# A change to a kernel

A Trainium2 kernel in Tile. Each change is traced through the code before it is run; then its result is given, and at the end why.

## The reference

~~~python
import jax, jax.numpy as jnp
from jax import lax
import numpy as np
D_MODEL = 1024
BATCH = 1
SEQ = 1024
DEPTH = 1
CHUNK = 64
Q_BLOCK = 128
SB_HEADS = 8
SB_HEAD_DIM = 64
SB_WIDTH = SB_HEADS * SB_HEAD_DIM
HG_HEADS = 4
HG_HEAD_DIM = 128
HG_WIDTH = HG_HEADS * HG_HEAD_DIM
N_BRANCH = 2
D_FF = 4 * D_MODEL
IN_COLS = 3 * SB_WIDTH + 4 * HG_WIDTH + N_BRANCH * D_MODEL
EPS = 1e-6
kernel_name = "hybrid_stickbreak_hgrn2_gated_merge"
def rmsnorm(x, g):
    xf = x.astype(jnp.float32)
    y = xf * lax.rsqrt(jnp.mean(xf * xf, axis=-1, keepdims=True) + EPS)
    return y * g.astype(jnp.float32)
def split_heads(t, n_heads):
    b, s, w = t.shape
    return t.reshape(b, s, n_heads, w // n_heads).transpose(0, 2, 1, 3)
def merge_heads(t):
    b, h, s, d = t.shape
    return t.transpose(0, 2, 1, 3).reshape(b, s, h * d)
def stick_breaking_attention(q, k, v):
    b, h, s, dh = q.shape
    nb = s // Q_BLOCK
    scale = dh ** -0.5
    qb = q.reshape(b, h, nb, Q_BLOCK, dh).transpose(2, 0, 1, 3, 4)
    kpos = jnp.arange(s)
    def block(args):
        qi, i = args
        qpos = i * Q_BLOCK + jnp.arange(Q_BLOCK)
        z = jnp.einsum('bhqd,bhkd->bhqk', qi, k) * scale
        mask = kpos[None, :] < qpos[:, None]
        log_beta = jax.nn.log_sigmoid(z)
        log_rem = jnp.where(mask, log_beta - z, 0.0)
        between = lax.cumsum(log_rem, axis=3, reverse=True) - log_rem
        w = jnp.where(mask, jnp.exp(log_beta + between), 0.0)
        return jnp.einsum('bhqk,bhkd->bhqd', w, v)
    out = lax.map(block, (qb, jnp.arange(nb)))
    return out.transpose(1, 2, 0, 3, 4).reshape(b, h, s, dh)
def hgrn2_chunkwise(q, k, v, log_f):
    b, h, s, dk = q.shape
    dv = v.shape[-1]
    nc = s // CHUNK
    def to_chunks(t):
        return t.reshape(b, h, nc, CHUNK, t.shape[-1]).transpose(2, 0, 1, 3, 4)
    qc, kc, vc, gc = to_chunks(q), to_chunks(k), to_chunks(v), to_chunks(log_f)
    causal = jnp.arange(CHUNK)[:, None] >= jnp.arange(CHUNK)[None, :]
    def step(state, inp):
        qi, ki, vi, gi = inp
        bcum = jnp.cumsum(gi, axis=2)
        diff = bcum[:, :, :, None, :] - bcum[:, :, None, :, :]
        decay = jnp.exp(jnp.where(causal[:, :, None], diff, -jnp.inf))
        scores = jnp.einsum('bhtd,bhsd,bhtsd->bhts', qi, ki, decay)
        o = jnp.einsum('bhts,bhse->bhte', scores, vi) \
            + jnp.einsum('bhtd,bhde->bhte', qi * jnp.exp(bcum), state)
        b_last = bcum[:, :, -1:, :]
        k_dec = ki * jnp.exp(b_last - bcum)
        state = jnp.exp(b_last[:, :, 0, :])[..., None] * state \
            + jnp.einsum('bhsd,bhse->bhde', k_dec, vi)
        return state, o
    s0 = jnp.zeros((b, h, dk, dv), jnp.float32)
    _, o = lax.scan(step, s0, (qc, kc, vc, gc))
    return o.transpose(1, 2, 0, 3, 4).reshape(b, h, s, dv)
def hybrid_layer(x, layer, norm1_g, w_in, b_gate, lb_logits, hg_norm_g, w_o_sb, w_o_hg, w_out,
                 norm2_g, w_ff1, w_ff2):
    f32 = jnp.float32
    xn = rmsnorm(x, norm1_g[layer])
    u = xn @ w_in[layer].astype(f32)
    c = np.cumsum([SB_WIDTH, SB_WIDTH, SB_WIDTH, HG_WIDTH, HG_WIDTH, HG_WIDTH, HG_WIDTH, D_MODEL])
    q_sb, k_sb, v_sb, f_raw, i_hg, q_hg, g_hg, gate_sb, gate_hg = jnp.split(u, list(c), axis=-1)
    o_sb = stick_breaking_attention(split_heads(q_sb, SB_HEADS), split_heads(k_sb, SB_HEADS),
                                    split_heads(v_sb, SB_HEADS))
    o_sb = merge_heads(o_sb)
    lb_all = jnp.cumsum(jax.nn.softmax(lb_logits.astype(f32), axis=0), axis=0)
    lb = lb_all[layer]
    sig = jax.nn.sigmoid(f_raw)
    f = lb + (1.0 - lb) * sig
    log_f = jnp.log(f)
    k_hg = (1.0 - lb) * jax.nn.sigmoid(-f_raw)
    o_hg = hgrn2_chunkwise(split_heads(jax.nn.silu(q_hg), HG_HEADS), split_heads(k_hg, HG_HEADS),
                           split_heads(i_hg, HG_HEADS), split_heads(log_f, HG_HEADS))
    o_hg = rmsnorm(o_hg, hg_norm_g[layer].reshape(HG_HEADS, 1, HG_HEAD_DIM))
    o_hg = merge_heads(o_hg) * jax.nn.silu(g_hg)
    bg = b_gate[layer].astype(f32)
    g_a = jax.nn.sigmoid(gate_sb + bg[:D_MODEL])
    g_b = jax.nn.sigmoid(gate_hg + bg[D_MODEL:])
    merged = g_a * (o_sb @ w_o_sb[layer].astype(f32)) + g_b * (o_hg @ w_o_hg[layer].astype(f32))
    h = x.astype(f32) + merged @ w_out[layer].astype(f32)
    hn = rmsnorm(h, norm2_g[layer])
    a = jnp.square(jax.nn.relu(hn @ w_ff1[layer].astype(f32)))
    h = h + a @ w_ff2[layer].astype(f32)
    return h
def setup_inputs(seed: int = 0) -> dict:
    key = jax.random.key(seed)
    ks = jax.random.split(key, 14)
    f32 = jnp.float32
    def nrm(k, shape, fan_in):
        return jax.random.normal(k, shape, f32) * (fan_in ** -0.5)
    return {
        "x": jax.random.normal(ks[0], (BATCH, SEQ, D_MODEL), f32),
        "norm1_g": 1.0 + 0.05 * jax.random.normal(ks[1], (DEPTH, D_MODEL), f32),
        "w_in": nrm(ks[2], (DEPTH, D_MODEL, IN_COLS), D_MODEL),
        "b_gate": 0.05 * jax.random.normal(ks[3], (DEPTH, N_BRANCH * D_MODEL), f32),
        "lb_logits": 0.5 * jax.random.normal(ks[4], (DEPTH + 1, HG_WIDTH), f32),
        "hg_norm_g": 1.0 + 0.05 * jax.random.normal(ks[5], (DEPTH, HG_WIDTH), f32),
        "w_o_sb": nrm(ks[6], (DEPTH, SB_WIDTH, D_MODEL), SB_WIDTH),
        "w_o_hg": nrm(ks[7], (DEPTH, HG_WIDTH, D_MODEL), HG_WIDTH),
        "w_out": nrm(ks[8], (DEPTH, D_MODEL, D_MODEL), D_MODEL),
        "norm2_g": 1.0 + 0.05 * jax.random.normal(ks[9], (DEPTH, D_MODEL), f32),
        "w_ff1": nrm(ks[10], (DEPTH, D_MODEL, D_FF), D_MODEL),
        "w_ff2": nrm(ks[11], (DEPTH, D_FF, D_MODEL), D_FF),
        "final_g": 1.0 + 0.05 * jax.random.normal(ks[12], (D_MODEL,), f32),
    }
def reference(x, norm1_g, w_in, b_gate, lb_logits, hg_norm_g, w_o_sb, w_o_hg, w_out,
              norm2_g, w_ff1, w_ff2, final_g):
    h = x.astype(jnp.float32)
    for layer in range(DEPTH):
        h = hybrid_layer(h, layer, norm1_g, w_in, b_gate, lb_logits, hg_norm_g, w_o_sb, w_o_hg,
                         w_out, norm2_g, w_ff1, w_ff2)
    return rmsnorm(h, final_g).astype(x.dtype)
_drawn_inputs = setup_inputs
def setup_inputs(seed=0):
    import zlib
    import numpy as np
    out = dict(_drawn_inputs(seed))
    spreads = {}
    factors = {'b_gate': 6.422, 'lb_logits': 2.921, 'hg_norm_g': 3.533}
    for name, (base, spread) in spreads.items():
        noise = np.random.default_rng([zlib.crc32(name.encode()), seed]).standard_normal(out[name].shape)
        drawn = base * np.exp(spread * noise) if base else spread * noise
        out[name] = __import__('jax').numpy.asarray(drawn.astype(out[name].dtype))
    for name, factor in factors.items():
        out[name] = (out[name] * factor).astype(out[name].dtype)
    return out
~~~

## The kernel

This version passes the check below. Parts that the changes do not touch are left out, as marked.

~~~python
from collections import deque
from contextlib import ExitStack
import concourse.bass as bass
import concourse.tile as tile
from concourse import mybir
from concourse._compat import with_exitstack
from concourse.masks import make_identity
F32 = mybir.dt.float32
F32R = mybir.dt.float32r
I32 = mybir.dt.int32
U8 = mybir.dt.uint8
AF = mybir.ActivationFunctionType
# ... lines 13 to 16 left out
P = 128
T = 1024
D = 1024
NT = T // P
KT = D // P
# ... lines 22 to 25 left out
NHG = 4
FF = 4096
NG = FF // 512
EPS = 1e-6
C_Q, C_K, C_V = 0, 512, 1024
C_F, C_I, C_QH, C_GH = 1536, 2048, 2560, 3072
C_GA, C_GB = 3584, 4608
# ... lines 33 to 50 left out
):
# ... lines 52 to 54 left out
    W_IN, W_OSB, W_OHG, W_OUT = w_in[0], w_o_sb[0], w_o_hg[0], w_out[0]
# ... lines 56 to 58 left out
    cpool = ctx.enter_context(tc.tile_pool(name="consts", bufs=1))
    small = ctx.enter_context(tc.tile_pool(name="small", bufs=2))
    spool = ctx.enter_context(tc.tile_pool(name="slots", bufs=N_FULL))
    hpool = ctx.enter_context(tc.tile_pool(name="halves", bufs=N_HALF))
    wpool = ctx.enter_context(tc.tile_pool(name="wts", bufs=2))
    psum = ctx.enter_context(tc.tile_pool(name="psum", bufs=8, space=PSUM))
    def slot(name, dt=F32):
        return spool.tile([P, 1024], dt, tag="s", name=name)
# ... lines 67 to 75 left out
    def dram(name, shape):
        return scratch.tile(shape, F32, tag=name, name=name)
# ... lines 78 to 108 left out
    def load(dst, src):
        last_load[0] = after(nc.sync.dma_start(dst, src), last_load[0])
# ... lines 111 to 128 left out
    def mul(out, a, b):
        return nc.vector.tensor_tensor(out=out, in0=a, in1=b, op=ALU.mult)
    def halves():
        return ((i, slice(i * 512, (i + 1) * 512)) for i in range(2))
# ... lines 133 to 136 left out
        for _ in range(n):
# ... lines 138 to 145 left out
    NPR = 44
    prm = cpool.tile([P, NPR], F32, tag="prm", name="prm")
# ... lines 148 to 162 left out
    def turn_vectors(i, j):
        c0, n = (sum(n for _, n in v) for v in (vectors[:i], vectors[i:j]))
# ... lines 165 to 169 left out
    G1, G2, BG, LB0, LB1, HGN = 0, 8, 16, 32, 36, 40
# ... lines 171 to 243 left out
    def norm_transpose(acts, half, b0, n, between=None):
# ... lines 245 to 253 left out
        ahead = 6 if between else 0
# ... lines 255 to 258 left out
        for kt in range(KT):
# ... lines 260 to 267 left out
            in_turn(
                "dve",
                nc.vector.scalar_tensor_tensor(
# ... lines 271 to 274 left out
                    op0=ALU.mult,
# ... lines 276 to 278 left out
    class Quads:
# ... lines 280 to 282 left out
        def part(t, pr, n):
            return t.rearrange("p (k t) -> p k t", k=2)[:, :, pr * P : (pr + n) * P]
        def fill(self, q, b0, src, name):
            for kp in range(KT // 2):
# ... lines 287 to 303 left out
                if q == 0:
                    self.split(1 + kp // 2, kp % 2, self.raw[q, kp], b0, 2)
        def split(self, i, kp, src, pr=0, n=4):
            if (i, kp) not in self.hl:
                self.hl[i, kp] = tuple(slot(f"sq{n_}{i}{kp}", F32R) for n_ in "hl")
            h, l = (self.part(t, pr, n) for t in self.hl[i, kp])
            self.last_lo = hi_lo(h, l, self.part(src, pr, n))
        def sums(self, pr, n, first=True, then=True):
            r = self.raw
            def tt(out, a, b, op):
                after(
                    nc.vector.tensor_tensor(
                        out=self.part(out, pr, n),
                        in0=self.part(a, pr, n),
                        in1=self.part(b, pr, n),
# ... lines 319 to 322 left out
            for kp in range(2):
                if pr == 0 and first:
                    self.s1.append(slot(f"sq1{kp}"))
                if first:
# ... lines 327 to 332 left out
        def sum_form(self, i):
# ... lines 334 to 341 left out
            for kp in range(2):
                self.split(i, kp, src[kp])
        def form(self, i, k, c0=0, n=512):
            h, l = self.hl[i, k // 2]
            c = (k % 2) * 512 + c0
# ... lines 347 to 352 stand in the diff
        def __init__(self, name, pieces, wide=False):
            self.name = name
# ... lines 355 to 358 left out
        def load(self, upto=None):
            self.raw = self.raw or []
            for i, dmas in list(enumerate(self.pieces))[len(self.raw) : upto]:
                if i in self.roomy:
                    r = slot(f"{self.name}r{i}")
                else:
                    r = wpool.tile([P, 1024], F32, tag="raw", name=f"{self.name}r{i}")
                for lo_c, n, src in dmas:
                    kt = src.shape[1]
                    dst = r.rearrange("p (k c) -> p k c", k=kt)
                    load(dst[:, :, lo_c : lo_c + n], src)
                self.raw.append(r)
        def split(self, upto=None):
            self.load(upto)
            self.hl = self.hl or []
            for i, r in list(enumerate(self.raw))[len(self.hl) : upto]:
                if self.wide:
                    h = slot(f"{self.name}h{i}", F32R)
                    l = slot(f"{self.name}l{i}", F32R)
                else:
                    h = wpool.tile([P, 1024], F32R, tag="whi", name=f"{self.name}h{i}")
                    l = wpool.tile([P, 1024], F32R, tag="wlo", name=f"{self.name}l{i}")
                lo = after(after(hi_lo(h, l, r), last_lo[0]), attended[0])
                if self.name == "wf1":
                    after(lo, silu[0])
                self.hl.append((h, l))
    def cols_unit(name, parts):
        dmas, c = [], 0
        for mat, c0, n in parts:
            dmas.append((c, n, mat[:, c0 : c0 + n].rearrange("(k p) c -> p k c", p=P)))
            c += n
        return Unit(name, [dmas])
    class Stream:
# ... lines 392 to 396 left out
        def add(self, units, body):
            self.jobs.append((units, body))
            return len(self.jobs)
        def _start(self):
            units, body = self.jobs[self.pos]
            for u in units:
                u.split()
# ... lines 404 to 406 left out
        def prefetch(self):
            nxt = []
            for us, _ in self.jobs[self.pos + 1 :]:
                nxt += [u for u in us if u.hl is None]
                if len(nxt) >= 2:
# ... lines 412 to 418 stand in the diff
            if self.gen is None:
                if self.pos >= len(self.jobs):
# ... lines 421 to 427 left out
        def advance(self, n, upto):
            for _ in range(n):
                if self.pos >= upto or not self.step():
                    return
        def finish(self, upto):
            while self.pos < upto:
                if not self.step():
                    return
    st = Stream()
    def three(ps, wh, wl, xh, xl, first, last, goes_on=False):
        matmul(ps, wh, xh, start=first, stop=False, skip_group_check=goes_on)
        matmul(ps, wh, xl, start=False, stop=False, skip_group_check=goes_on)
        matmul(ps, wl, xh, start=False, stop=last, skip_group_check=goes_on)
    def proj_half(ps, hl, mov, nk, half, wcol=lambda k: k * P, ts=slice(0, 512)):
# ... lines 442 to 448 left out
    def proj_jobs(group, acts):
        def body():
            for half in range(2):
                for name, unit, ep in group:
                    ps = bank(f"{name}_{half}")
                    yield from proj_half(ps, unit.hl[0], acts.mov, KT, half)
                    ep(ps, half)
        return st.add([u for _, u, _ in group], body)
    def token_steps(name, unit, acts, tbs, epilogue, lo_last=False, n=256):
        pk = 1024 // n
        for tb in tbs:
            ps = bank(f"{name}_{tb}")[:, 0:n]
            for lo in (False, True) if lo_last else (None,):
                for kt in range(KT):
# ... lines 463 to 465 left out
                    if lo is None:
                        three(ps, sh, sl, wh[:, cs], wl[:, cs], kt == 0, kt == KT - 1)
                        if kt < KT - 1 and kt % pk == pk - 1:
                            yield
                    elif lo:
                        matmul(ps, sh, wl[:, cs], start=False, stop=kt == KT - 1)
# ... lines 472 to 478 left out
    def wide_unit(name, mat, c0, n=256):
        rows = 1024 // n * P
        return Unit(
            name,
            [
                [(0, n, mat[r : r + rows, c0 : c0 + n].rearrange("(k p) c -> p k c", p=P))]
# ... lines 485 to 488 left out
    xn = Acts("xn")
    def first_norms(tbs):
# ... lines 491 to 504 left out
        for tb in tbs:
            first = tb == tbs[0]
# ... lines 507 to 529 left out
    def v_epilogue(quad):
        def ep(ps, tb):
# ... lines 532 to 540 left out
    def qk_epilogue(h):
        def ep(ps, half):
# ... lines 543 to 563 left out
    class FirstUnit(Unit):
        def load(self, upto=None):
            if self.raw is None:
                r = wpool.tile([P, 1024], F32, tag="raw", name=f"{self.name}r0")
                dst = r.rearrange("p (k c) -> p k c", k=KT)
                for ks in (slice(0, 4), slice(4, 8)):
                    for c, n, src in self.pieces[0]:
                        load(dst[:, ks, c : c + n], src[:, ks])
                self.raw = [r]
                self.hl = [
                    tuple(
                        wpool.tile([P, 1024], F32R, tag=n, name=f"{self.name}{n}")
                        for n in ("whi", "wlo")
                    )
                ]
        def split(self, part=None):
            if part is None:
                return
            cs = slice(part * 512, (part + 1) * 512)
            (h, l), r = self.hl[0], self.raw[0]
            hi_lo(h[:, cs], l[:, cs], r[:, cs])
    def first_job():
        name, u_qk, ep = qk_item(0)
# ... lines 587 to 603 left out
    j_qk = {0: j_first}
    for h in range(1, NHS):
        j_qk[h] = proj_jobs([qk_item(h)], xn)
# ... lines 607 to 612 left out
    def scores(h, qb):
# ... lines 614 to 618 left out
        for s0 in range(0, nk, step):
# ... lines 620 to 630 left out
            c0, e = int(s0 == 0), m - (s0 + m == nk)
# ... lines 632 to 640 left out
    def weights(h, qb):
# ... lines 642 to 645 left out
        for i, (a, b) in enumerate(parts):
            rr = rm[:, a:b][:, ::-1]
            sc = nc.vector.tensor_tensor_scan(
# ... lines 649 to 701 left out
    def values(h, qc):
# ... lines 703 to 727 left out
        to_come[h] = to_come.get(h, NT // 2) - 1
        if r and to_come[h] == 0:
            od[pair] = dram(f"od{pair}", [P, 1024])
            nc.gpsimd.dma_start(od[pair], osb.pop(pair))
    hg, ohg = {}, {}
    hg_sum, hg_level = [None], [None]
    def hg_slot(h, key, half):
        if half == 0:
            hg[h, key] = slot(f"{key}{h}")
        return hg[h, key][:, half * 512 : (half + 1) * 512]
    def f_epilogue(h):
        def ep(ps, half):
            pp, k = hg_slot(h, "pp", half), hg_slot(h, "k", half)
            nc.scalar.activation(k, ps, AF.Sigmoid, scale=-1.0)
            nc.scalar.activation(pp, ps, AF.Sigmoid)
            nc.vector.tensor_scalar(
                out=k, in0=k, scalar1=oml[:, h : h + 1], scalar2=None, op0=ALU.mult
            )
            nc.vector.tensor_scalar(
                out=pp,
                in0=pp,
                scalar1=oml[:, h : h + 1],
                scalar2=lb[:, h : h + 1],
                op0=ALU.mult,
                op1=ALU.add,
            )
        return ep
    class ByParts(Unit):
        def split(self, upto=None):
            self.load()
            if self.hl is None:
                self.hl = []
            else:
                Unit.split(self, upto)
    u_i = wide_unit("wi", W_IN, C_I, HGW)
    u_i.__class__ = ByParts
    def i_job():
        unit = u_i
        vs = []
        def ep(ps, tb):
            for h in range(NHG):
                if tb == 0:
                    vs.append(slot(f"v{h}"))
                    hg[h, "v"] = vs[h]
# ... lines 772 to 774 left out
        return st.add([unit], lambda: token_steps("pji", unit, xn, range(NT), ep, n=HGW))
    def silu_epilogue(h, key):
        def ep(ps, half):
            t = hg_slot(h, key, half)
# ... lines 779 to 796 stand in the diff
    def make_masks():
        mscr = slot_n("mscr", 4 * P, I32)
# ... lines 799 to 802 left out
        after(nc.vector.tensor_tensor(out=m_gt, in0=m_x, in1=m_s, op=ALU.is_gt), bounded[0])
        after(nc.vector.tensor_scalar(out=m_odd, in0=m_s, scalar1=1, scalar2=None, op0=ALU.bitwise_and), bounded[0])
        nc.vector.tensor_tensor(out=m_x, in0=m_x, in1=m_s, op=ALU.bitwise_xor)
        def add_mask(l, m_if):
# ... lines 807 to 810 left out
            made = nc.vector.scalar_tensor_tensor(
                out=m, in0=m_s, scalar=1.0, in1=m_if, op0=ALU.is_equal, op1=ALU.mult
            )
            masks.append(m)
# ... lines 815 to 817 left out
        mul(m_odd, m_odd, m_gt)
# ... lines 819 to 825 left out
    def hg_levels(h):
        dec, k, q = (hg[h, n] for n in ("pp", "k", "q"))
        sc = hg[h, "sc"] = slot(f"sc{h}")
        def scores_of(name):
            open_block("main")
            banks = []
            for half in range(2):
# ... lines 833 to 836 left out
                banks.append(S)
            return banks
        def pairs_of(name, n, *products):
            t, h_, l_ = (slot_n(f"{name}_{x}", n, d) for x, d in zip("xhl", (F32, F32R, F32R)))
            for (a, b, w), (i, cs) in zip(products, halves()):
                x = mul(t[:, cs].rearrange("p (n c) -> p n c", c=w) if w else t[:, 0:n], a, b)
                after(x, turn_lo[0] if "sd0" in name else None)
            return name, n, h_, l_, x, hi_lo(h_, l_, t)
        def sums_of(pairs):
# ... lines 846 to 848 left out
            for c0 in range(0, n, 512):
                S = bank(f"{name}_{c0}")
                matmul(S, ones, h_[:, c0 : c0 + 512], start=True, stop=False)
                matmul(S, ones, l_[:, c0 : c0 + 512], start=False, stop=True)
                banks.append(S)
# ... lines 854 to 856 left out
        def lay(mask, S, H):
            right = sc.rearrange("p (c n two h) -> p c n two h", c=NT, two=2, h=H)[:, :, :, 1]
# ... lines 859 to 862 left out
        def diagonal(sums, behind=None):
            for i, cs in halves():
                after(mul(chunks(sc[:, cs]), chunks(sums[i]), over_chunks(ident)), behind)
        pairs = pairs_of(f"sd{h}", T, (k, q, 0))
        for _, cs in halves():
            after(mul(q[:, cs], q[:, cs], dec[:, cs]), pairs[4])
        if h == 0:
            u_i.split(1)
        yield
        for l in range(7):
# ... lines 873 to 877 left out
            if l == 0:
# ... lines 879 to 881 left out
                if h == 0:
                    u_i.split(2)
            elif l == 1:
                if h == 0:
                    u_i.split(3)
# ... lines 887 to 892 left out
                if h == 0:
                    u_i.split()
# ... lines 895 to 907 left out
            for half_, cs in halves():
                kv, qv, dv = (blocks_of(t[:, cs], H) for t in (k, q, dec))
                left, right = (dv[:, :, i, H - 1 : H] for i in range(2))
                mul(kv[:, :, 0, :], kv[:, :, 0, :], right.to_broadcast([P, n, H]))
                mul(qv[:, :, 1, :], qv[:, :, 1, :], left.to_broadcast([P, n, H]))
                hg_level[0] = mul(right, right, left)
# ... lines 914 to 922 left out
            elif l == 2:
                for m, S in zip(masks[-2:], sums):
                    lay(m, S, 2)
            if l < 2:
                pass
            elif l < 5:
                for half_, cs in halves():
                    nc.vector.copy_predicated(
                        chunks(sc[:, cs]), over_chunks(masks[l - 1]), chunks(banks[half_])
                    )
            else:
                for i, b in enumerate(blocks):
                    src = S[0:H].rearrange("p (c b t) -> p c b t", c=NT, t=H)[:, :, i, :]
# ... lines 936 to 942 stand in the diff
        open_block("main")
        for half in range(2):
# ... lines 945 to 951 left out
        st.finish(j_i)
        open_block("main")
        for half in range(2):
# ... lines 955 to 959 left out
            for j in range(4 - half):
# ... lines 961 to 965 left out
                else:
                    hg_sum[0] = nc.vector.scalar_tensor_tensor(
# ... lines 968 to 971 left out
                        op0=ALU.mult,
# ... lines 973 to 976 left out
        for half in range(2):
# ... lines 978 to 980 left out
            on = slot_n(f"hon{h}_{half}", 512)
            for j in range(4):
                c = 4 * half + j
                cs, js = slice(c * P, (c + 1) * P), slice(j * P, (j + 1) * P)
                matmul(po[:, js], sc[:, cs], v[:, cs], start=True, stop=c == 0)
                if c:
                    matmul(po[:, js], qh[:, cs], Ss[:, cs], start=False, stop=True)
            for j in range(4):
                js = slice(j * P, (j + 1) * P)
                nc.scalar.activation(on[:, js], po[:, js], AF.Square, accum_out=ssq[:, j : j + 1])
            rstd = inv_rms(ssq, 4, 1.0 / P, f"hn{h}_{half}")
            mul(chunks(on), chunks(po), rstd.unsqueeze(2).to_broadcast([P, 4, P]))
            ons.append(on)
            yield
        for half, cs in halves():
            open_block("main")
            pot = bank(f"pot{h}_{half}")
# ... lines 998 to 1013 stand in the diff
            self.t = {}
        def put(self, i, src, behind=None):
            h, l = slot(f"{self.name}h{i}", F32R), slot(f"{self.name}l{i}", F32R)
            after(hi_lo(h, l, src), behind)
            self.t[i] = (h, l)
# ... lines 1019 to 1022 left out
    a_sb, a_hg = Split("asb"), Split("ahg")
    mgs = Acts("ms")
    def half(name, dt=F32):
        return hpool.tile([P, 512], dt, tag="h", name=name)
    def add(out, a, b):
# ... lines 1028 to 1035 stand in the diff
    fd = {m: [dram(f"fd{m}{kp}", [P, 2, 512]) for kp in range(2)] for m in ("1", "2", "3", "4", "a")}
    def out_block(i, j):
        return W_OUT[i * 512 : (i + 1) * 512, j * 512 : (j + 1) * 512]
# ... lines 1039 to 1045 left out
                    rs = slice(r * P, (r + 1) * P)
                    after(nc.gpsimd.dma_start(tw[i][rs], src[rs], accum_op=op), lastsel[0])
                    yield
# ... lines 1049 to 1055 stand in the diff
        def __init__(self, cb):
            dmas = [
                [(0, P, W_IN[:, gate_cols(w, cb)].rearrange("(k p) c -> p k c", p=P))]
                for w in range(2)
            ]
            super().__init__(f"wga{cb}", dmas)
        def split(self):
            if self.hl is not None:
                return
            self.load()
            ra, rb = self.raw
            h, l = (
                wpool.tile([P, 1024], F32R, tag=t, name=f"{self.name}{t}") for t in ("whi", "wlo")
            )
            hi_lo(h, l, ra)
            sub(rb, ra, rb)
            sub(rb[:, 512:], rb[:, 512:], rb[:, 0:512])
            self.hl = [(h, l)]
        def split_t(self):
            if len(self.hl) == 1:
# ... lines 1076 to 1082 stand in the diff
            wh, wl = u.hl[wt]
            for k in range(4):
                c = (w0 + k) * P
                xh, xl = xn.mov(k0 + k, half_)
                three(
                    ps, wh[:, c : c + P], wl[:, c : c + P], xh, xl, start and k == 0, k == 3, True
                )
                if k % 2 == 1:
                    yield
# ... lines 1092 to 1098 stand in the diff
                load(osb[cb - 3], od[cb - 3])
# ... lines 1100 to 1107 stand in the diff
            add(p14, p1, p4)
            if cb == 3 or cb == KT - 1:
# ... lines 1110 to 1118 stand in the diff
    def load_g1(cb):
        g1r[cb] = half(f"g1r{cb}")
        load(g1r[cb], gd[cb])
    forms, whole = {}, {}
    WAIT = 5
    def whole_input(i, j):
        for kp in range(2):
            h, l = (t.bitcast(F32) for t in xn.t[i, 2 * j + kp])
            nc.gpsimd.dma_start(l, h, accum_op=ALU.add)
            whole[i, j, kp] = l
    def sum_forms():
        raw = whole
        def split(m, kp, src):
            forms[m, kp] = tuple(slot(f"gs{n}{m}{kp}", F32R) for n in "hl")
            hi_lo(*forms[m, kp], src)
# ... lines 1134 to 1137 left out
        for kp in range(2):
# ... lines 1139 to 1145 left out
            split(6, kp, s2[kp])
            yield
        for kp in range(2):
            split(5, kp, s1[kp])
            yield
        for kp in range(2):
            s3 = slot(f"gs3{kp}")
            sub(s3, raw[0, 0, kp], raw[1, 0, kp])
# ... lines 1154 to 1161 stand in the diff
            yield
# ... lines 1163 to 1169 stand in the diff
        def body():
            if cp == 0:
                side.append(sum_forms())
            for j in range(2):
                cb = 2 * cp + j
                if 1 < cb + 1 < KT:
                    load_g1(cb + 1)
                g1 = g1r[cb]
                for i, cs in halves():
# ... lines 1179 to 1181 left out
                    ):
                        next(side[0], None)
                        yield
                    if i == 0:
                        mul(g1, ps, g1)
                        nc.gpsimd.dma_start(yd[cb][:, i, :], g1)
                    else:
                        y = half(f"ys{cb}")
# ... lines 1190 to 1204 stand in the diff
            self.cb = cb
        def load(self):
            cb = self.cb
            self.raw = [
                wpool.tile([P, 1024], F32, tag="raw", name=f"wg{cb}r{i}") for i in range(2)
            ]
            for i, s_, which in ((0, 0, 0), (0, 1, 1), (1, 1, 1)):
                load(
                    self.raw[i][:, s_ * 512 : (s_ + 1) * 512].rearrange("p (k c) -> p k c", k=4),
                    W_IN[i * 512 : (i + 1) * 512, gate_cols(which, cb)].rearrange(
# ... lines 1215 to 1220 stand in the diff
                W_OHG[:, cb * P : (cb + 1) * P].rearrange("(k p) c -> p k c", p=P),
# ... lines 1222 to 1230 stand in the diff
            s0, s1 = slice(0, 512), slice(512, 1024)
            first = behind if self is gates_in[1] else None
            after(sub(r0[:, s0], r0[:, s1], r0[:, s0]), first)
            sub(r1[:, s0], r1[:, s1], r0[:, s0])
            h, l = (
                wpool.tile([P, 1024], F32R, tag=t, name=f"{t}g{cb}") for t in ("whi", "wlo")
            )
            after(hi_lo(h, l, r1), behind)
            self.w = {6: (h[:, s0], l[:, s0]), 3: (h[:, s1], l[:, s1])}
            sub(r0[:, s1], r1[:, s1], r0[:, s1])
# ... lines 1241 to 1246 stand in the diff
        def product(self, i, ps, start):
            open_block("fill")
# ... lines 1249 to 1254 left out
        def hg_product(self, i):
            open_block("fill")
            ps = bank(f"pyh{self.cb}_{i}")
            for _ in proj_half(ps, self.hg, a_hg.mov, 4, i):
# ... lines 1259 to 1265 stand in the diff
            self.u2 = half(f"gu{self.cb}")
            self.u2_sum = add(self.u2, self.p[:, 0:512], self.X)
            while owed_lo:
                after(owed_lo.pop()(), self.u2_sum)
# ... lines 1270 to 1272 left out
        def x7(self):
# ... lines 1274 to 1276 left out
            add(p1, p1, self.X)
            add(p14, p14, self.X)
# ... lines 1279 to 1284 stand in the diff
            mul(p1, p1, ps)
            add(y, y, p1)
            self.out(1, y)
        def y3(self):
            self.product(3, self.Y, False)
# ... lines 1290 to 1295 stand in the diff
            add(y, y, self.u2)
            self.out(0, y)
        def out(self, i, y):
            kp, j = self.cb // 2, self.cb % 2
            if i == 0:
# ... lines 1301 to 1304 left out
                owed_lo.append(lambda: self.late_form(lo_sub(l, y, h), y))
            if self.cb < 4:
                return
            def put(m, t):
                nc.gpsimd.dma_start(fd[m][kp - 2][:, j, :], t)
            a, b = gp[self.cb - 4].y, self.y
            a11, a21, a12, a22 = (t[:, c : c + 512] for t in (a, b) for c in (0, 512))
            if i == 1:
                s1 = half(f"fs1{self.cb}")
                sub(s1, a21, a22)
                put("a", a22)
                sub(a21, a11, a21)
                sub(a11, s1, a11)
                if self.cb == KT - 1:
                    last_form.update({"3": a21, "2": a11})
                else:
                    put("3", a21)
                    put("2", a11)
                put("1", s1)
        def late_form(self, lo, y):
            kp, j = self.cb // 2, self.cb % 2
            if self.cb >= 4:
                add(y, y, gp[self.cb - 4].y[:, 0:512])
# ... lines 1328 to 1335 stand in the diff
            v.y5()
            if n:
                n.split(v.u2_sum)
                n.load_sums()
                if m:
                    m.load()
            else:
# ... lines 1343 to 1352 stand in the diff
    hsrc, hd = {}, {}
    g2b = [None]
    def norm2_token(tb):
# ... lines 1356 to 1359 left out
        for i, cs in enumerate(cuts):
# ... lines 1361 to 1367 left out
            sums.append(ssq)
        r = inv_rms(sums, 1, 1.0 / D, f"n2_{tb}")
        yield
        for cs in cuts:
            turn_dve(
                nc.vector.scalar_tensor_tensor(
                    out=hsrc[tb][:, cs], in0=hres[tb][:, cs], scalar=r, in1=g2b[0][:, cs],
                    op0=ALU.mult, op1=ALU.mult,
                )
            )
        hd[tb] = dram(f"hd{tb}", [P, D])
# ... lines 1379 to 1384 left out
    def out_operands(w=(), m=(), behind=False):
        for n in w:
            out_form[n] = out_unit(n, tw[int(n)] if len(n) == 1 else out_block(int(n[0]) - 1, int(n[1]) - 1))
            out_form[n].split()
        for n in m:
            merged[n] = []
            raw = []
            for kp in range(2):
                if kp and n in last_form:
                    r = half(f"m{n}r{kp}")
                    load(r, fd[n][kp][:, 0])
                else:
                    r = slot(f"m{n}r{kp}")
                    load(r.rearrange("p (k t) -> p k t", k=2), fd[n][kp])
                h, l = slot(f"m{n}h{kp}", F32R), slot(f"m{n}l{kp}", F32R)
                merged[n].append((h, l))
                raw.append((h[:, : r.shape[1]], l[:, : r.shape[1]], r))
# ... lines 1402 to 1404 left out
            def split(raw=raw):
                for h, l, r in raw:
                    hi_lo(h, l, r)
            if behind:
                return split
            split()
# ... lines 1411 to 1497 left out
    class UpPair:
        def __init__(self, j):
            self.j = j
        def load(self):
            self.raw = []
            for i in range(2):
                if self.j < 3:
                    r = slot(f"w1_{self.j}r{i}")
                else:
                    r = wpool.tile([P, 1024], F32, tag="raw", name=f"w1_{self.j}r{i}")
                r = r.rearrange("p (k c) -> p k c", k=4)
                src = W_F1[i * 512 : (i + 1) * 512, self.j * 256 : (self.j + 1) * 256]
                load(r, src.rearrange("(k p) c -> p k c", p=P))
                self.raw.append(r)
        def split(self):
            self.split_b11()
            self.split_b2()
# ... lines 1515 to 1561 left out
        def product(self, i, ps, start, stop=False, c0=0, n=512, ks=range(4)):
# ... lines 1563 to 1569 left out
        def put(self, m, t, n=1):
            dst = ad[self.j // 2][:, m - 1 : m - 1 + n, self.j % 2, :]
            nc.sync.dma_start(dst, t.rearrange("p (m t) -> p m t", m=n))
        def w1(self, c0=0, n=512):
# ... lines 1574 to 1579 left out
        def w2(self, c0=0, n=512, ks=range(4)):
# ... lines 1581 to 1703 left out
        for n, cs in (
            (n, slice(h.start + p * 512 // parts, h.start + (p + 1) * 512 // parts))
            for p in range(parts)
            for n, h in halves()
        ):
# ... lines 1709 to 1734 left out
        for m, b0, b1, _ in GROUPS[gi]:
# ... lines 1736 to 1777 left out
    def down_products(c, tb, m, sh, sl, th, tl, c0=0, n=512, first=0, last=NCH - 1):
# ... lines 1779 to 1781 left out
        ts_, cs = slice(tb * P, (tb + 1) * P), slice(c0, c0 + n)
# ... lines 1783 to 1787 left out
    def land(m, tb, part=slice(0, 512)):
        for q, sign in LANDS[m]:
            h = hres[2 * tb + int(q[0]) - 1]
            c0 = (int(q[1]) - 1) * 512
# ... lines 1792 to 1794 left out
    def mlp_down():
        for i, (gi, c) in enumerate(steps):
# ... lines 1797 to 1807 left out
            else:
                for tb in range(3):
# ... lines 1810 to 1812 left out
                    if tb == 2:
                        y = slot(f"y{NT - 3}")
                        nc.gpsimd.tensor_tensor(
                            out=y[:, 512:1024], in0=hres[NT - 3][:, 512:1024],
                            in1=gfb[0][:, 512:1024], op=ALU.mult,
# ... lines 1818 to 1825 left out
                for part in (slice(0, 256), slice(256, 512)):
                    down_products(c, 3, *ops[i][0], part.start, 256, first=c)
# ... lines 1828 to 1833 left out
            if i < NT - 1:
                for tb in (0, 1) if i == 0 else (i + 1,):
                    hres[tb] = slot(f"hb{tb}")
                    load(hres[tb], hd[in_half(tb)])
            if gi == 1 and c == 0:
                gfb[0] = slot("gf")
                load(gfb[0], final_g.partition_broadcast(P))
            if last and c < 4:
# ... lines 1842 to 1845 left out
                mul(hres[2 * c + 1][:, 0:512], hres[2 * c + 1][:, 0:512], gfb[0][:, 0:512])
# ... lines 1847 to 1849 left out
    u_qk0.load()
    u_v0.roomy = (1,)
    u_v0.load(1)
    load_x(2)
    u_v0.load()
# ... lines 1855 to 1857 left out
    turns["on"] = True
# ... lines 1859 to 1861 left out
    norm_transpose(xn, 0, 0, 2, lambda: keep_warm(1))
    st.advance(4, 1)
    u_v0.split()
    norm1((2, 3))
    st.advance(3, 1)
    norm_transpose(xn, 0, 2, 2)
    st.advance(5, 1)
    norm1(range(4, NT))
    st.advance(4, 1)
    norm_transpose(xn, 1, 0, 4)
    turns["on"] = False
# ... lines 1873 to 1875 left out
    st.advance(11, j_qk[0])
    scores(*items[0])
    weights(*items[0])
# ... lines 1879 to 1885 stand in the diff
    done = 0
    for i, it in enumerate(items):
        if i + 1 < len(items):
            weights(*items[i + 1])
        if i + 2 < len(items):
            st.finish(j_qk[items[min(i + 4, len(items) - 1)][0]])
            scores(*items[i + 2])
# ... lines 1893 to 1899 stand in the diff
            if before:
                values(*before)
        r = turn(*it, between)
        if i == len(items) - 2:
            attended[0] = turn_lo[0]
        if it[1] != NT - 1:
# ... lines 1906 to 1921 stand in the diff
            for g in (lev, tail):
                if next(g, StopIteration) is not StopIteration:
                    going = True
                    owed += FILL[h]
# ... lines 1926 to 1936 stand in the diff
    turns["on"], turns["act"], turns["dve"] = True, None, None
    out_start()
    g2b[0] = slot("g2b")
    load(g2b[0], norm2_g[0].partition_broadcast(P))
# ... lines 1941 to 1944 left out
    def norm_to(tb):
        for _ in sides[tb]:
            pass
    for tb in range(NT):
# ... lines 1949 to 1952 left out
        if tb in (4, 6):
            turns["on"] = tb == 4
            hn.fill(0, tb - 4, hsrc, "hn")
            turns["on"] = True
    turns["on"] = False
    pairs[2].load()
    first[0].w1(0, 256)
    hn.fill(1, 0, hsrc, "hn")
    first[0].w1(256, 256)
    norm_to(NT - 1)
    first[1].w1()
# ... lines 1964 to 1966 left out
    first[0].w2()
    first[1].w2()
    for u in first:
        last_evac[0] = after(u.sum_hi(1), last_evac[0])
    hn.sums(2, 2, then=False)
    first[0].sum_lo(1)
    hn.sum_form(6)
    after(first[1].sum_lo(1), hn.last_lo)
    pairs[2].w1()
    for u in first:
        u.x6()
    first[0].sum_split(0)
    hn.sum_form(5)
    first[1].sum_hi(0)
    after(first[1].sum_lo(0), hn.last_lo)
    for u in first:
        u.y5()
    hn.sum_form(7)
    for u in first:
        u.x7()
    hn.sums(0, 4, first=False)
# ... lines 1988 to 1998 left out
def kernel(**inputs):
# ... lines 2000 to 2006 left out
    for name in _INS:
        a = _np.ascontiguousarray(inputs[name])
        arrays[f"in_{name}_dram"] = a
        args.append(
            nc.dram_tensor(
# ... lines 2012 to 2014 left out
    for i, (shape, dtype) in enumerate(_OUTS):
        dt = _mybir.dt.from_np(_np.dtype(dtype))
        args.append(nc.dram_tensor(f"out_{i}_dram", shape, dt, kind="ExternalOutput").ap())
# ... lines 2018 to 2022 left out
~~~

## The check

Each version is built for the chip and then run in the instruction-level simulator with its race detector on. The run must end, and the outputs must be finite and agree with the reference within bounds. A version can fail by a data race, a semaphore race, a deadlock, NaN or inf, wrong values, a read of memory that it has not written, or a refusal by the build. The simulator fills memory that was never written with NaN and refuses most reads of bytes that still belong to an earlier tile. Tile gives a tile its slot at its first write; tiles of one tag take their slots in the order in which the code first writes them, while other ready work may be reordered; a deadlock over slots is found when the kernel is built.

## Change 1, to the kernel above

~~~diff
--- before.py
+++ after.py
@@ -347,6 +347,7 @@
             return h[:, c : c + n], l[:, c : c + n]
     class Unit:
         late = False
+        ahead = True
         roomy = ()
         def split_t(self):
             pass
@@ -412,7 +413,8 @@
                     break
             if nxt:
                 nxt[0].split()
-                nxt[0].split_t()
+                if nxt[0].ahead:
+                    nxt[0].split_t()
             if len(nxt) > 1:
                 nxt[1].load()
         def step(self):
@@ -779,18 +781,17 @@
             nc.scalar.activation(t, ps, AF.Sigmoid)
             silu[0] = mul(t, ps, t)
         return ep
-    j_hg, j_q = {}, {}
-    def hg_jobs(h):
-        for key, c0, ep in (
-            ("f", C_F, f_epilogue(h)),
-            ("q", C_QH, silu_epilogue(h, "q")),
-            ("g", C_GH, silu_epilogue(h, "g")),
-        ):
-            u = cols_unit(f"w{key}{h}", [(W_IN, c0 + h * P, P)])
-            j_hg[h] = proj_jobs([(f"pj{key}{h}", u, ep)], xn)
-            if key == "q":
-                j_q[h] = j_hg[h]
-    hg_jobs(0)
+    j_f, j_q = {}, {}
+    def f_job(h):
+        u = cols_unit(f"wf{h}", [(W_IN, C_F + h * P, P)])
+        j_f[h] = proj_jobs([(f"pjf{h}", u, f_epilogue(h))], xn)
+    def q_job(h):
+        u = cols_unit(f"wq{h}", [(W_IN, C_QH + h * P, P)])
+        j_q[h] = proj_jobs([(f"pjq{h}", u, silu_epilogue(h, "q"))], xn)
+    for h in range(2):
+        f_job(h)
+        q_job(h)
+    q_job(2)
     ones = cpool.tile([P, P], F32R, tag="ones", name="ones")
     nc.gpsimd.memset(ones.bitcast(F32), 1.0)
     masks = []
@@ -936,7 +937,8 @@
                     nc.scalar.copy(chunks(sc)[b : b + H, :, b + H : b + 2 * H], src)
             yield
     def hg_tail(h):
-        dec, k, q, g, v, sc = (hg.pop((h, n)) for n in ("pp", "k", "q", "g", "v", "sc"))
+        dec, k, q, v, sc = (hg.pop((h, n)) for n in ("pp", "k", "q", "v", "sc"))
+        on_t = slot(f"on{h}")
         fc = small.tile([P, NT], F32, tag="fc", name=f"fc{h}")
         nc.vector.tensor_copy(fc, chunks(dec)[:, :, P - 1])
         kh, qh, ktk, Ss = k, q, dec, k
@@ -998,16 +1000,11 @@
             for j in range(4):
                 js = slice(j * P, (j + 1) * P)
                 transpose(pot[:, js], ons[half][:, js])
-            nc.vector.scalar_tensor_tensor(
-                out=g[:, cs],
-                in0=pot,
-                scalar=prm[:, HGN + h : HGN + h + 1],
-                in1=g[:, cs],
-                op0=ALU.mult,
-                op1=ALU.mult,
+            nc.scalar.activation(
+                on_t[:, cs], pot, AF.Copy, scale=prm[:, HGN + h : HGN + h + 1]
             )
             yield
-        ohg[h] = g
+        ohg[h] = on_t
     class Split:
         def __init__(self, name):
             self.name = name
@@ -1028,8 +1025,9 @@
         return nc.vector.tensor_tensor(out=out, in0=a, in1=b, op=ALU.add)
     def sub(out, a, b):
         return nc.vector.tensor_tensor(out=out, in0=a, in1=b, op=ALU.subtract)
-    pd = [dram(f"pd{cb}", [P, 2, 512]) for cb in range(KT)]
-    gd = [dram(f"gd{cb}", [P, 512]) for cb in range(KT)]
+    NG = KT + 2
+    pd = [dram(f"pd{cb}", [P, 2, 512]) for cb in range(NG)]
+    gd = [dram(f"gd{cb}", [P, 512]) for cb in range(NG)]
     yd = [dram(f"yd{cb}", [P, 2, 512]) for cb in range(KT)]
     tws = dram("tw", [512, 4, 512])
     tw = {i: tws[:, i - 1, :] for i in range(1, 5)}
@@ -1049,7 +1047,10 @@
     def gate_bias(which, cb):
         return prm[:, BG + which * KT + cb : BG + which * KT + cb + 1]
     def gate_cols(which, cb):
-        c0 = (C_GA, C_GB)[which] + cb * P
+        if cb < KT:
+            c0 = (C_GA, C_GB)[which] + cb * P
+        else:
+            c0 = C_GH + (2 * (cb - KT) + which) * P
         return slice(c0, c0 + P)
     class RawUnit(Unit):
         late = True
@@ -1076,7 +1077,8 @@
                 t = slot(f"{self.name}t", F32R)
                 self.hl.append((t[:, 0:512], t[:, 512:]))
                 hi_lo(*self.hl[1], self.raw[1][:, 512:])
-    raw_units = [RawUnit(cb) for cb in range(KT)]
+    raw_units = [RawUnit(cb) for cb in range(NG)]
+    raw_units[KT].ahead = False
     def raw_job(cb):
         u = raw_units[cb]
         def steps_of(ps, wt, w0, half_, k0, start):
@@ -1092,7 +1094,7 @@
         def body():
             p1, p14, g1 = (half(f"{n}_{cb}") for n in ("p1", "p14", "g1"))
             ps, p4 = bank(f"pga{cb}"), bank(f"pgq{cb}")
-            if cb >= 6:
+            if 6 <= cb < KT:
                 load_g1(cb - 6)
             if 3 <= cb < KT - 1:
                 osb[cb - 3] = slot(f"osr{cb}")
@@ -1100,8 +1102,7 @@
             yield from steps_of(ps, 0, 0, 0, 0, True)
             hi_behind[0] = nc.scalar.copy(p1, ps)
             nc.scalar.dma_start(pd[cb][:, 0, :], p1)
-            if cb == 0:
-                u.split_t()
+            u.split_t()
             st.prefetch()
             hi_behind[0] = None
             yield from steps_of(p4, 1, 0, 1, 4, True)
@@ -1110,9 +1111,13 @@
                 whole_input(1, int(cb == KT - 1))
             nc.gpsimd.dma_start(pd[cb][:, 1, :], p14)
             yield from steps_of(ps, 0, 4, 0, 4, False)
-            nc.scalar.activation(g1, ps, AF.Sigmoid, bias=gate_bias(0, cb))
-            (nc.gpsimd if cb < 2 else nc.scalar).dma_start(gd[cb], g1)
-            if cb >= 4:
+            if cb < KT:
+                nc.scalar.activation(g1, ps, AF.Sigmoid, bias=gate_bias(0, cb))
+            else:
+                nc.scalar.activation(g1, ps, AF.Sigmoid)
+                mul(g1, ps, g1)
+            nc.scalar.dma_start(gd[cb], g1)
+            if 4 <= cb < KT:
                 a_sb.put(cb - 4, osb.pop(cb - 4))
         return st.add([u], body)
     side, g1r = [], {}
@@ -1154,8 +1159,8 @@
             yield
             split(7, kp, s3)
             yield
-        gp[0].load()
-        gp[0].load_sums()
+        gates_in[0].load()
+        gates_in[0].load_sums()
         for kp in range(2):
             s4 = slot(f"gs4{kp}")
             sub(s4, raw[0, 1, kp], s2[kp])
@@ -1163,7 +1168,7 @@
             split(3, kp, s4)
             yield
         yield from range(4)
-        gp[0].split()
+        gates_in[0].split()
     def sb_job(cp):
         src = W_OSB[:, cp * 256 : (cp + 1) * 256].rearrange("(k p) c -> p k c", p=P)
         unit = Unit(f"wo0{cp}", [[(0, 256, src)]])
@@ -1190,15 +1195,13 @@
                         nc.scalar.copy(y, ps)
                         nc.scalar.dma_start(yd[cb][:, i, :], y)
         return st.add([unit], body)
-    j_raw = []
-    hg_jobs(1)
+    f_job(2)
     j_i = i_job()
-    j_raw.append(raw_job(0))
-    hg_jobs(2)
-    j_raw.append(raw_job(1))
-    j_raw.append(raw_job(2))
-    hg_jobs(3)
-    j_raw += [raw_job(cb) for cb in range(len(j_raw), KT)]
+    raw_job(KT)
+    f_job(3)
+    raw_job(KT + 1)
+    q_job(3)
+    j_raw = [raw_job(cb) for cb in range(KT)]
     j_sb = [sb_job(cp) for cp in range(4)]
     class GatePair:
         def __init__(self, cb):
@@ -1215,6 +1218,8 @@
                         "(k p) c -> p k c", p=P
                     ),
                 )
+            if cb >= KT:
+                return
             self.wo = half(f"wor{cb}")
             load(
                 self.wo.rearrange("p (k c) -> p k c", k=4),
@@ -1222,9 +1227,13 @@
             )
         def load_sums(self):
             cb = self.cb
-            self.p, self.y = slot(f"pr{cb}"), slot(f"yr{cb}")
-            for t, d in ((self.p, pd), (self.y, yd)):
-                load(t.rearrange("p (k t) -> p k t", k=2), d[cb])
+            self.p = slot(f"pr{cb}")
+            load(self.p.rearrange("p (k t) -> p k t", k=2), pd[cb])
+            if cb >= KT:
+                load_g1(cb)
+                return
+            self.y = slot(f"yr{cb}")
+            load(self.y.rearrange("p (k t) -> p k t", k=2), yd[cb])
         def split(self, behind=None):
             cb = self.cb
             r0, r1 = self.raw
@@ -1241,6 +1250,8 @@
             h, l = (slot(f"tg{n}{cb}", F32R) for n in "hl")
             after(hi_lo(h, l, r0), behind)
             self.w.update({5: (h[:, s0], l[:, s0]), 7: (h[:, s1], l[:, s1])})
+            if cb >= KT:
+                return
             h, l = (half(f"wo{n}{cb}", F32R) for n in "hl")
             hi_lo(h, l, self.wo)
             self.hg = h, l
@@ -1259,7 +1270,17 @@
                 pass
             return ps
         def gate(self, t, which):
-            nc.scalar.activation(t, t, AF.Sigmoid, bias=gate_bias(which, self.cb))
+            if self.cb < KT:
+                nc.scalar.activation(t, t, AF.Sigmoid, bias=gate_bias(which, self.cb))
+            else:
+                s = half(f"gs{self.cb}")
+                nc.scalar.activation(s, t, AF.Sigmoid)
+                mul(t, t, s)
+        def gated(self, which, first, second):
+            h = 2 * (self.cb - KT) + which
+            for (_, cs), t in zip(halves(), (first, second)):
+                mul(ohg[h][:, cs], ohg[h][:, cs], t)
+            a_hg.put(h, ohg[h])
         def x6(self):
             self.X = bank(f"gX{self.cb}")
             self.product(6, self.X, True)
@@ -1279,6 +1300,9 @@
             self.gate(p1, 1)
             self.gate(p14, 0)
         def late_half(self):
+            if self.cb >= KT:
+                self.gated(0, g1r[self.cb], self.p[:, 512:1024])
+                return
             ps = self.hg_product(1)
             p1, p14, y = self.p[:, 0:512], self.p[:, 512:1024], self.y[:, 512:1024]
             mul(y, y, p14)
@@ -1290,6 +1314,9 @@
             add(self.u2, self.u2, self.Y)
             self.gate(self.u2, 1)
         def early_half(self):
+            if self.cb >= KT:
+                self.gated(1, self.u2, self.p[:, 0:512])
+                return
             ps = self.hg_product(0)
             y = self.y[:, 0:512]
             mul(self.u2, self.u2, ps)
@@ -1328,8 +1355,9 @@
                 nc.gpsimd.dma_start(fd["4"][kp - 2][:, j, :], y)
             return lo
     last_form, owed_lo = {}, []
-    gp = [GatePair(cb) for cb in range(KT)]
-    gates_in = [gp[4 * i + j] for j in range(4) for i in range(2)]
+    gp = [GatePair(cb) for cb in range(NG)]
+    gates_in = gp[KT:] + [gp[4 * i + j] for j in range(4) for i in range(2)]
+    SB_HELD = {KT: 2, KT + 1: 1, 0: 1}
     def gates():
         for v, n, m in zip(gates_in, gates_in[1:] + [None], gates_in[2:] + [None] * 2):
             v.x6()
@@ -1343,10 +1371,14 @@
                 out_form["11"].split(1)
                 last_lo[0] = v.u2_sum
                 out_form["11"].split()
+            st.advance(SB_HELD.get(v.cb, 0), j_sb[3])
             v.x7()
             v.late_half()
+            st.advance(SB_HELD.get(v.cb, 0), j_sb[3])
             v.y3()
             v.early_half()
+            if v.cb == 0:
+                st.finish(j_sb[3])
         owed_lo.pop()()
     hres = []
     hn = Quads()
@@ -1879,7 +1911,7 @@
     st.advance(1, j_qk[0])
     scores(*items[1])
     st.finish(j_qk[0])
-    n_fill = 9 * (j_q[1] - j_qk[0]) + 9
+    n_fill = 9 * (j_q[2] - j_qk[0]) + 9
     n_first = 3
     ready = deque()
     wsums = out_weight_sums()
@@ -1893,7 +1925,7 @@
         if i % 2 == 1:
             next(wsums, None)
         want = n_first + (i + 1) * (n_fill - n_first) // len(items)
-        st.advance(want - done, j_q[1])
+        st.advance(want - done, j_q[2])
         done = want
         before = ready.popleft() if ready else None
         def between():
@@ -1906,16 +1938,16 @@
             between()
         if r:
             ready.append(r)
-    st.finish(j_q[1])
-    st.advance(1, j_hg[1])
+    st.finish(j_q[2])
+    st.advance(1, j_f[2])
     while ready:
         values(*ready.popleft())
-    FILL = (3.75, 3.3, 2.7, 2.5, 2.9)
+    FILL = (3.4, 2.6, 2.3, 2.2, 2.7)
     owed = 0.0
     for h in range(NHG + 1):
         lev = hg_levels(h) if h < NHG else iter(())
         tail = hg_tail(h - 1) if h > 0 else iter(())
-        upto = (j_hg[2], j_hg[3], j_raw[5], j_sb[1], j_sb[3])[h]
+        upto = (j_f[3], j_raw[1], j_raw[5], j_sb[1], j_sb[2])[h]
         going = True
         while going:
             going = False
@@ -1926,11 +1958,10 @@
                     st.advance(int(owed), upto)
                     owed -= int(owed)
         if h + 1 < NHG:
-            st.finish(j_hg[h + 1])
-        if h > 1:
-            a_hg.put(h - 2, ohg[h - 2], hg_level[0])
-    a_hg.put(NHG - 1, ohg[NHG - 1])
-    st.finish(j_sb[3])
+            st.finish(max(j_f[h + 1], j_q[h + 1]))
+    st.finish(j_sb[2])
+    for _ in side[0]:
+        pass
     gates_in[1].load()
     gates()
     first = pairs[:2]
~~~

### Trace

1. The hunks in order.
- `Unit.ahead`, and `prefetch` calls `split_t` only if it is set. It touches tag "raw" and slot `…t`.
- `hg_jobs` becomes `f_job` and `q_job`; the g job is gone. New order: f0 q0 f1 q1 q2, then f2, i, raw 8, f3, raw 9, q3, raw 0..7.
- `hg_tail` writes new slot `on{h}` by an ACT Copy from PSUM instead of multiplying into `g`.
- `NG = KT + 2` = 10; `pd` and `gd` get 10 entries, `yd` keeps 8. `gate_cols` reaches C_GH for cb 8, 9.
- `raw_job`: bounds on cb, `split_t` always, silu for cb >= 8, `gd` stores all on scalar.
- `sum_forms` loads and splits `gates_in[0]`, now pair 8.
- `GatePair`: early returns, `load_g1(8/9)`, silu in `gate`, new `gated`.
- `gates_in` = 8, 9, 0, 4, 1, 5, 2, 6, 3, 7; job `j_sb[3]` is run inside `gates()`.
- The driver: new limits, `FILL`, `a_hg.put` removed from the loop, `side[0]` drained.

2. Does `NG` clash? The module sets `NG = FF // 512` = 8, and the function now makes it local with 10. The printed reads of `NG` are `range(NG)` for `pd`, `gd`, `raw_units` and `gp`, all after the assignment. No other printed read exists.

3. Columns. cb=8 gives `C_GH + (0 + which) * P`, heads 0 and 1; cb=9 gives heads 2 and 3. The last column is 3072+512=3584=C_GA, so the range is exact. `gate_bias` would index `prm` wrongly for cb 8, but both calls are under `cb < KT`.

4. Which quadrant is which in `gated`? In `raw_job`, `ps` sums k 0..3 and 4..7 of weight `a` over token half 0, so `g1` is which 0, half 0. In the ordinary `late_half`, `p14` (gate 0) and `p1` (gate 1) multiply half 1; in `early_half`, `u2` (gate 1) multiplies half 0. Hence `gated(0, g1r, p14)` and `gated(1, u2, p1)` both pass (half 0, half 1). Silu: `mul(g1, ps, g1)` and `mul(t, t, s)` are x·sigmoid(x). `p1` and `p14` are gated in `x7` before `late_half`; `u2` in `y3` before `early_half`. The values agree.

5. Operand legality. `mul(g1, ps, g1)` has one PSUM input on VectorE, within the Trainium skill's PSUM limit of one PSUM tensor input. The new Copy reads `pot` with a `[P, 1]` scale; the ScalarE page of the Trainium skill allows scale as a per-partition pointer operand. `on_t` is written in both halves by `for half, cs in halves()` before `ohg[h] = on_t`, and carries norm times HGN, with silu(g) applied in `gated`. Closed.

6. Are pp, k and q ready for each head? Before head 0, `st.finish(j_q[2])` gives f0 q0 f1 q1 q2. After h=1, `max(j_f[2], j_q[2])` gives f2; after h=2, `max(j_f[3], j_q[3])` is q3, the later job. `v` is guarded by `st.finish(j_i)` in the tail. The `u_i` path: `st.advance(1, j_f[2])` starts f2, whose following job is i, as g1's was; `ByParts.split` then sets `hl = []` and the level code calls `u_i.split(1)` onwards.

7. Raw slots (bufs=2). During job i the next units are raw 8 and wf3. Raw 8 takes ra and rb; `split` frees ra; rb stays because `ahead` is False. wf3 takes ra's slot. In raw 8's body `u.split_t()` precedes `st.prefetch()`, so rb is free before wf3 splits and raw 9 asks for two slots. raw 9 keeps `ahead = True`, then `u.split_t()` does nothing because `len(self.hl)` is 2. Middle and last: raw 3 and raw 7 follow the same path. No cycle.

8. Does `whole_input` destroy a low part still needed? At cb=3 it runs `whole_input(1, 0)`: token half 1, k tiles 0..3. Raw jobs read only (half 0, k 0), (half 1, k 4) and (half 0, k 4). All f, q, i jobs and raw 8, 9 now precede raw 0, so no later job reads that quadrant. Raw 8 and 9 miss the test `cb == 3 or cb == KT - 1`. Closed.

9. New names and moved reads. `gd[8]`, `gd[9]`, `pd[8]`, `pd[9]` are stored in raw 8 and 9, and read in `load_sums`, traced after the sb jobs begin. `self.y` is not set for 8 and 9; its readers `late_half` and `early_half` return first, so `out` and `late_form` never run for them. `self.wo` and `self.hg` are likewise skipped. `owed_lo` stays empty through pairs 8 and 9, so `while owed_lo` is a no-op.

10. `a_hg` readers. Pair 8 puts heads 0, 1 and pair 9 puts 2, 3. Pair 0 calls `hg_product(1)` in `late_half`, after all four. Closed.

11. `yd[6]`, `yd[7]` come from sb job 3, now inside `gates()`. Pair 6's `load_sums` is traced at v=2, pair 7's at v=3, while `st.finish(j_sb[3])` is at v=0. Pair 4's at v=0 reads `yd[4]`, from sb job 2, already finished. Advances are 2+2+1+1+1+1, then the finish. Order holds.

12. Can holding wo03 make a slot cycle? Tags "whi" and "wlo" have two slots. At v=8 live are wo03 and pair 8; `n.split` for pair 9 asks for a third. It is freed by pair 8's product 3, or by the end of sb job 3. Product 3 needs `self.w[3]`, the sum forms and `Y`, all written before; it does not read pair 9's weights, so a wait, not a cycle. The loads are chained by `last_load`: `load_g1(7)` may come behind pair 0's raw loads, which wait for pair 9's split, which waits for product 3; product 3 does not need `load_g1(7)`. The chain ends.

13. Slots "s". In the loop pressure falls: g's four slots and three early `a_hg` puts (six slots) go, while `on` adds one per tail. After the fill jobs, the 7 slots of f0 q0 g0 f1 q1 stay 7 with f0 q0 f1 q1 q2. In `gates()` the eight `asb` slots live up to pair 0, beside four `ohg` becoming eight `ahg`. sb job 3 asks for no new "s" slot, but its `load_g1(7)` is in the load chain behind `pr9`; `pr0` and `yr0` load at v=9, after it. N_FULL and N_HALF are left out, so the totals cannot be formed.

14. Halves. Pairs 8 and 9 drop `wor`, `woh`, `wol` (three) and add `g1r` plus a short-lived `gs`, while job 3 adds `g1r6`, `g1r7` and `ys`. `gs` is freed by the `mul` right after it, `ys` by its store. No hold on these names waits on a later name, as far as the lines show.

15. Weighing. No certain fault appears. The riskiest new access is pair 6's load of `yd[6]` with job 3 moved into `gates()`, closed by `if v.cb == 0: st.finish(j_sb[3])`. The remaining risk is a slot deadlock in `gates()` from `asb` living longer. The forecast is a pass.

Verdict before the run: it passes the check (chance of passing: 73 in 100).

### Result

The version passed the check. It also gave the right result on a Trainium2 chip.

## Why change 1 passed

A near version produced NaN or inf:

~~~text
NonfiniteError: yd7_130 has 65536 nan elements, 50%
~~~

From that version to this one:

~~~diff
--- before.py
+++ after.py
@@ -1378,4 +1378,6 @@
             v.y3()
             v.early_half()
+            if v.cb == 0:
+                st.finish(j_sb[3])
         owed_lo.pop()()
     hres = []
@@ -1963,5 +1965,4 @@
     gates_in[1].load()
     gates()
-    st.finish(j_sb[3])
     first = pairs[:2]
     turns["on"], turns["act"], turns["dve"] = True, None, None
~~~

It could most easily have broken at `yd`. Job `j_sb[3]` (`cp = 3`) stores `yd[6]` and `yd[7]`; the driver used to finish it before `gates()` and now finishes only `j_sb[2]`. `gates()` reads these tiles back through `load(self.y.rearrange("p (k t) -> p k t", k=2), yd[cb])`: pair 6 while `v` is pair 2, pair 7 while `v` is pair 3. The rule comes from the code and the stated check: a read traced before its write has no writer to wait for, and unwritten memory holds NaN.

`if v.cb == 0: st.finish(j_sb[3])` keeps it right. Pair 0 is third in `gates_in`, so every store is traced before either load.

The near version finished the job only after `gates()`. It had just the `SB_HELD` advances, 2+2+1+1+1+1 = 8 steps, and the message reports 65536 NaN elements in `yd7_130`. `yd[7]` has 128·2·512 = 131072 elements, so one token half was missing. It was likely the second, stored last by `nc.scalar.dma_start(yd[cb][:, i, :], y)`; the message does not say which half. It names only `yd7`, so `yd[6]` had likely been stored by then.

The trace in hindsight. The forecast was right. Step 11 decided it: it placed both late loads, listed the advances (eight steps in six calls) and found the finish at pair 0 ahead of them. Step 15 named `yd[6]` as the riskiest access; the near run failed on `yd[7]`, which the same line protects.



Steps 13 and 14 rested on left-out sizes, `N_FULL` and `N_HALF`. The pass settles those doubts, and step 12's question whether wo03 held into `gates()` makes a slot cycle: the build found no deadlock. The chip run gave the right result too.

To carry over. When a producer job is moved inside the loop that reads its DRAM tiles back, find the first load of each tile and check that the job is finished, not merely advanced some steps, before that load in code order.
